# A change to a kernel

A Trainium2 kernel in raw Bass. Each change is traced through the code before it is run; then its result is given, and at the end why.

## The inputs

From the reference program:

~~~python
D_MODEL = 2048
BATCH = 1
SEQ = 256
DEPTH = 1
N_MEM = 256
D_MIX = D_MODEL
GROUP_W = D_MIX // 4
GLA_HEADS = 4
GLA_DV = GROUP_W // GLA_HEADS
GLA_DK = GLA_DV // 2
GLA_QK = GLA_HEADS * GLA_DK
GLA_V = GLA_HEADS * GLA_DV
GLA_RANK = 16
GLA_GATE_NORM = 16.0
GLA_CHUNK = 64
FNET_GROUPS = 4
FNET_CH = GROUP_W // FNET_GROUPS
HY_W = GROUP_W
HY_ORDER = 2
HY_BANDS = 16
HY_EMB = 2 * HY_BANDS + 1
HY_FFN = 64
HY_DECAY_SLOW = -math.log(1e-2) / 1.5
HY_DECAY_FAST = -math.log(1e-2) / 0.3
SC_W = GROUP_W
SHORT_W = 3
IN_SPLITS = (GLA_QK, GLA_QK, GLA_V, GLA_V, 2 * GLA_RANK, GROUP_W, 3 * HY_W, 3 * SC_W)
D_IN = 2 * GLA_QK + 2 * GLA_V + 2 * GLA_RANK + GROUP_W + 3 * HY_W + 3 * SC_W
XA_HEADS = 4
XA_HD = D_MODEL // XA_HEADS
D_FF = ((8 * D_MODEL // 3 + 255) // 256) * 256
EPS = 1e-6
DEPTH_2 = 2
CHUNK = 64
Q_BLOCK = 128
N_A = DEPTH_2 // 2
N_B = DEPTH_2 - N_A
CONV_E = D_MODEL
CONV_WIDTH = 31
DIFF_HEADS = 8
DIFF_HEAD_DIM = 128
DIFF_V = DIFF_HEADS * 2 * DIFF_HEAD_DIM
def setup_inputs(seed=0):
    out = dict(first_inputs(seed))
    for name, value in second_inputs(seed + 1).items():
        if name != "x":
            out[name + "_2"] = value
    return out
def setup_inputs(seed=0):
    import zlib
    import numpy as np
    out = dict(_drawn_inputs(seed))
    spreads = {}
    factors = {'gla_gk_b': 4.565,
     'gla_norm_g': 8.0,
     'hy_ffn_b1': 8.0,
     'hy_ffn_b2': 7.66,
     'hy_sin_freq': 8.0,
     'grp_norm_g': 3.203,
     'mem_norm_g': 8.0,
     'a_norm_g_2': 4.831,
     'a_dw_b_2': 2.892,
     'a_ln_g_2': 6.014,
     'a_ln_b_2': 6.394,
     'kv_norm_g_2': 5.857,
     'k_norm_g_2': 8.0,
     'b_norm_g_2': 6.071,
     'b_q_norm_g_2': 8.0,
     'b_subln_g_2': 8.0}
    for name, (base, spread) in spreads.items():
        noise = np.random.default_rng([zlib.crc32(name.encode()), seed]).standard_normal(out[name].shape)
        drawn = base * np.exp(spread * noise) if base else spread * noise
        out[name] = __import__('jax').numpy.asarray(drawn.astype(out[name].dtype))
    for name, factor in factors.items():
        out[name] = (out[name] * factor).astype(out[name].dtype)
    return out
~~~

## The kernel

This version passes the check below. Parts that the changes do not touch are left out, as marked.

~~~python
import math
from collections import deque
import numpy as np
import concourse.bass as bass
from concourse import mybir
F32 = mybir.dt.float32
F32R = mybir.dt.float32r
U32 = mybir.dt.uint32
AF = mybir.ActivationFunctionType
AL = mybir.AluOpType
AX = mybir.AxisListType
P = 128
T = 256
D = 2048
# ... lines 15 to 17 left out
CW = 31
LAM_INIT = 0.8 - 0.6 * math.exp(-0.3)
# ... lines 20 to 28 left out
class Queue:
# ... lines 30 to 44 left out
    def dma(self, line, out, in_, *after):
        self.wait(*after)
        line[1] += 16
        self.todo.append(lambda e: e.dma_start(out, in_).then_inc(line[0], 16))
        return line[0], line[1]
# ... lines 50 to 60 left out
        self.ap, self.read = ap, None
def build_program(nc, I, C, out, upto=99, dbg=None):
    base = (nc.sbuf_base + 31) // 32 * 32
    def at(name, kb, shape, dt=F32):
        return nc.alloc_sbuf_tensor_at(name, [P] + shape, dt, offset=base + int(kb * KB))
# ... lines 66 to 69 left out
    pe, act, dve, pool, sp = (Queue(sem(f"s_{n}")) for n in ("pe", "act", "dve", "pool", "sp"))
    X = at("X", 0, [2, D])
    Ahi, Alo = at("Ahi", 16, [16, T], F32R), at("Alo", 32, [16, T], F32R)
    RAW = at("RAW", 48, [4, 2048])
    WHI, WLO = at("WHI", 80, [4, 1024], F32R), at("WLO", 96, [4, 1024], F32R)
    IDN = at("IDN", 112, [128])
    ONE = at("ONE", 112.5, [128])
# ... lines 77 to 80 left out
    AR = 122
    banks = [nc.alloc_psum_tensor(f"ps{i}", [P, 512], F32) for i in range(8)]
    gemm_banks = deque([(Bank(banks[0]), Bank(banks[1])), (Bank(banks[2]), Bank(banks[3]))])
    pa = deque([Bank(banks[4]), Bank(banks[5])])
    pb = deque([Bank(banks[6]), Bank(banks[7])])
    def take(ring):
        b = ring.popleft()
        ring.append(b)
        return b
    def copy_a(o, i, *after, scale=1.0, func=AF.Copy, bias=None, acc=None):
        kw = {} if bias is None else {"bias": bias}
        if acc is not None:
            kw["accum_out"] = acc
        return act(lambda e: e.activation(o, i, func, scale=scale, **kw), *after)
    def copy_v(o, i, *after):
        return dve(lambda e: e.tensor_copy(o, i), *after)
    def tt(o, a, b, op, *after, q=None):
        return (q or dve)(lambda e: e.tensor_tensor(o, a, b, op), *after)
    def ts(o, a, s1, op0, s2, op1, *after, q=None):
        if op1 is None:
            return (q or dve)(lambda e: e.tensor_scalar(o, a, s1, None, op0), *after)
        return (q or dve)(lambda e: e.tensor_scalar(o, a, s1, s2, op0, op1), *after)
    def stt(o, a, s, b, op0, op1, *after):
        return dve(lambda e: e.scalar_tensor_tensor(out=o, in0=a, scalar=s, in1=b, op0=op0, op1=op1), *after)
    def mm(o, l, r, start, stop, *after, signal=False):
        return pe(lambda e: e.matmul(o, l, r, start=start, stop=stop, skip_group_check=True), *after, signal=signal)
# ... lines 107 to 110 left out
    def line(name):
        return [sem(name), 0]
# ... lines 113 to 118 left out
    t_one = pool(lambda e: e.memset(ONE[:, :], 1.0))
# ... lines 120 to 135 left out
    t_msk = pool.dma(line("d_msk"), MSK[:, :], C["masks"])
    b = take(pa)
    t = tr(b.ap[:, 0:48], GRAW[0:48, 0, :], t_id, signal=True, n=48)
    b.read = t_gn = copy_v(GC[:, 0, 0:48], b.ap[:, 0:48], t)
    t_late = {}
    def turn_gains():
        for g0 in (0, 3):
            b = take(pa)
            for g in range(g0, g0 + 3):
                t = tr(b.ap[:, (g - g0) * 128:(g - g0 + 1) * 128], GRAW[:, g, :], t_id, t_g, z0, b.read, signal=g == g0 + 2)
# ... lines 146 to 148 left out
            else:
                b.read = t_late["gc"] = copy_v(GC[:, 3:6, :], b.ap[:, 0:384].rearrange("p (g c) -> p g c", c=128), t)
    where = {name: (g, r) for name, _, _, g, r in GAINS}
    def gain(name, k=0):
        g, r = where[name]
        return GC[:, g, r + k:r + k + 1]
    def tap(j, kt):
        r = j * 16 + kt
        return GC[:, 2 + r // 128, r % 128:r % 128 + 1]
    chunks = []
    def plan(name, c0, w, r0=0, kt=16, n=1, order=None):
        W = I[name]
        W = W[0] if len(W.shape) == 3 else W
        for i in range(n):
            chunks.append((W, c0 + i * w, w, r0, kt, order or list(range(0, kt, 4 if w == 512 else 16))))
# ... lines 164 to 170 left out
    for a, b in ((0, 6), (6, 11)):
# ... lines 172 to 174 left out
        plan("w_down", 0, 512, r0=a * 512, kt=(b - a) * 4, n=4)
# ... lines 176 to 182 left out
    plan("b_w_out_2", 0, 512, n=4)
    pieces, halves = [], []
    for W, c0, w, r0, kt, order in chunks:
        per = 4 if w == 512 else 16
        for k in order:
            src = W[r0 + k * P:r0 + (k + per) * P, c0:c0 + w].rearrange("(k p) c -> p k c", p=P)
            ks = 2 if w == 512 else 16
            for h in range(per // ks):
                halves.append((len(pieces), h * ks * w, ks, w))
# ... lines 192 to 198 stand in the diff
            return
        state["dma"] += 1
        src, per, w = pieces[n]
        dst = RAW[:, n % 4, 0:per * w].rearrange("p (k c) -> p k c", c=w)
        landed[n] = sp.dma(lines[n % 4], dst, src, taken.get(n - 4))
    for _ in range(4):
        load_piece()
    def split_half():
        h = state["split"]
        if h >= len(halves):
            return
        state["split"] += 1
# ... lines 211 to 214 left out
        on_pool = state["pool"]
        lo_at[h] = tt(lo, raw, f(hi), AL.subtract, landed[n], hi_at[h], used.get(h - 4), q=pool if on_pool else dve)
# ... lines 217 to 219 left out
    bg = deque()
    def chunk(xT, ready, consume):
        _, _, w, _, kt, order = chunks[state["chunk"]]
        state["chunk"] += 1
        xhi, xlo = xT
        pair = take(gemm_banks)
        k = 0
        seq = [k0 + j for k0 in order for j in range(4 if w == 512 else 16)]
        while k < kt:
            while state["split"] <= min(state["half"] + 3, len(halves) - 1):
                split_half()
            h = state["half"]
            state["half"] += 1
            ks = halves[h][2]
            hi, lo = (s[:, h % 4, 0:ks * w].rearrange("p (k c) -> p k c", c=w) for s in (WHI, WLO))
            for j in range(ks):
                kk = seq[k + j]
                while kk not in ready:
                    bg.popleft()()
                for t in range(2):
                    o = pair[t].ap[:, 0:w]
                    s = slice(t * P, (t + 1) * P)
                    mm(o, xhi[:, kk, s], hi[:, j, :], k + j == 0, False, hi_at[h], lo_at[h], ready[kk],
                       pair[t].read if k + j == 0 else None)
                    mm(o, xhi[:, kk, s], lo[:, j, :], False, False)
# ... lines 245 to 251 stand in the diff
            b.read = None
        reads = consume([b.ap[:, 0:w] for b in pair], last)
        for b in pair:
            b.read = reads
        return last
    def drain():
        while bg:
            bg.popleft()()
    stat = [8]
    def cols(n):
        if stat[0] + n > 256:
            stat[0] = 8
        stat[0] += n
        return ST[:, stat[0] - n:stat[0]]
    def rstd(ss, width, after):
        n = ss.shape[-1]
        r = cols(n)
        t = ts(r, ss, 1.0 / width, AL.mult, EPS, AL.add, after, q=pool)
        return r, pool(lambda e: e.tensor_tensor(r, r, HALF[:, 0:n], AL.pow), t, t_half)
    def squares(src, junk, ready, free=None):
        ss = cols(2)
        toks = [copy_a(junk[:, t, :], src[:, t, :], ready, free, func=AF.Square, acc=ss[:, t:t + 1]) for t in range(2)]
        r, t = rstd(ss, D, toks)
        return r, t, toks
    def to_T(src, dst, kts, g, ready, free=None, tag=None):
        hi, lo = dst
        done = {}
        for k0 in range(kts[0], kts[1], 2):
            b = take(pa)
            for k in (k0, k0 + 1):
                for t in range(2):
                    o = (k - k0) * T + t * P
                    last = tr(b.ap[:, o:o + P], src(t, k), t_id, ready, b.read, signal=(k > k0 and t == 1))
            if g is None:
                o, i = hi[:, k0:k0 + 2, :], b.ap[:, :].rearrange("p (k c) -> p k c", c=T)
                th = copy_a(o, i, last, free)
                tl = tt(lo[:, k0:k0 + 2, :], i, f(o), AL.subtract, last, th, free)
                done[k0] = done[k0 + 1] = [th, tl]
            else:
                i = [b.ap[:, j * T:(j + 1) * T] for j in range(2)]
                th = [copy_a(hi[:, k0 + j, :], i[j], last, free, t_late.get("gc"), t_gn, scale=g(k0 + j)) for j in range(2)]
                for j in range(2):
                    k = k0 + j
                    done[k] = stt(lo[:, k, :], i[j], g(k), f(hi[:, k, :]), AL.mult, AL.subtract, last, th, free)
            b.read = [done[k0], done[k0 + 1]]
# ... lines 297 to 300 left out
    def add_x(i, xready, S=None):
        def consume(ps, t):
            c = slice(i * 512, (i + 1) * 512)
            r = [tt(X[:, h, c], ps[h], X[:, h, c], AL.add, t, xready) for h in range(2)]
            if S is None:
                return r
            if i == 0:
                S["ss"] = cols(8)
            q = [copy_a(ps[h], X[:, h, c], r[h], func=AF.Square, acc=S["ss"][:, 4 * h + i:4 * h + i + 1]) for h in range(2)]
            if "dst" in S:
                for k in (4 * i, 4 * i + 2):
                    bg.append(lambda k=k: S["T"].update(to_T(nat(X), S["dst"], (k, k + 2), S["gain"], r, S["free"])))
            if i == 3:
                ss = cols(2)
                a = dve(lambda e: e.tensor_reduce(ss, S["ss"].rearrange("p (h c) -> p h c", c=4), AX.X, AL.add), q)
# ... lines 316 to 319 left out
    l_dbg = line("d_dbg") if dbg else None
    def dump(name, ap, *after):
        if dbg and name in dbg:
            dumps.append(sp.dma(l_dbg, dbg[name], ap, *after))
# ... lines 324 to 329 left out
    IDF = at("IDF", AR + 44, [4, T])
    CC = at("CC", AR + 48, [2, 128])
    ALT = at("ALT", AR + 49, [2, 128])
    HX = at("HX", AR + 50, [2, 2, 512])
    U = at("U", AR + 58, [2, 512])
    UP = at("UP", AR + 62, [2, 512])
    UN = at("UN", AR + 66, [2, 512])
    CWB = at("CWB", AR + 70, [3, 512])
    Y = at("Y", AR + 76, [4, 512])
    hT = to_T(nat(X), A, (0, 16), lambda k: gain("norm", k), t_x)
# ... lines 340 to 345 stand in the diff
    W1 = at("W1", AR + 50, [64])
    W2 = at("W2", AR + 50.25, [64])
    FT = at("FT", AR + 50.5, [T])
    S1 = at("S1", AR + 51.5, [T])
    S2 = at("S2", AR + 52.5, [T])
    S3 = at("S3", AR + 53.5, [T])
    W3 = at("W3", AR + 26, [2048])
    DEC = at("DEC", AR + 58, [1024])
    WIN = at("WIN", AR + 62, [1024])
    HF = at("HF", AR + 66, [2, 1024])
    ED = at("ED", AR + 74, [2, 1024])
    t_f = pool.dma(l_f, W1[0:33, :], I["hy_ffn_w1"][0])
    t_f = pool.dma(l_f, W2[0:64, :], I["hy_ffn_w2"][0])
    t_f = pool.dma(l_f, FT[0:33, :], C["feats"])
    t_w3 = pool.dma(line("d_hw3"), W3[0:64, :], I["hy_ffn_w3"][0])
# ... lines 361 to 364 left out
    f_state = {}
    def sine(ps, bias, o, after):
        a = ts(o, ps, bias, AL.add, HFQ, AL.mult, after, t_gc)
        k = ts(S3[0:64, :], o, 1.0 / (2 * math.pi), AL.mult, MAGIC, AL.add, a)
        k = ts(S3[0:64, :], S3[0:64, :], -MAGIC, AL.add, None, None, k)
        for c in (C1, C2, C3):
            a = stt(o, S3[0:64, :], -c, o, AL.mult, AL.add, k, a)
        a = ts(o, o, 3.1415925, AL.min, -3.1415925, AL.max, a)
        return copy_a(o, o, a, func=AF.Sin)
    def filt1():
        b = take(pa)
        t = mm(b.ap[0:64, 0:T], W1[0:33, :], FT[0:33, :], True, True, t_f, b.read, signal=True)
        f_state["h1"] = b.read = sine(b.ap[0:64, 0:T], HB1, S1[0:64, :], t)
    def filt2():
# ... lines 379 to 385 stand in the diff
            dec = I["hy_decay"].flatten()[o * 1024:(o + 1) * 1024].partition_broadcast(P)
            td = pool.dma(l_dec, DEC[:, :], dec, free, t_gc)
            ta = copy_a(DEC[:, :], DEC[:, :], td, func=AF.Abs)
            sk = pool.dma(l_sk, TMP[0:1, 0:512], I["hy_skip"][0, o:o + 1, :], f_state.get("skip"))
            tf = []
            for t in range(2):
                tw = copy_a(WIN[:, :], DEC[:, :], ta, tf, t_c, free, func=AF.Exp, scale=ALT[:, t, 64:65])
                for half in range(2):
                    b = take(pa)
                    tm = mm(b.ap[:, :], S2[0:64, t * P:(t + 1) * P],
                            W3[0:64, o * 1024 + half * 512:o * 1024 + (half + 1) * 512], True, True,
                            f_state["h2"], t_w3, b.read, signal=True)
                    b.read = tt(HF[:, t, half * 512:(half + 1) * 512], b.ap[:, :], WIN[:, half * 512:(half + 1) * 512],
# ... lines 399 to 402 left out
            for t in range(2):
                te.append(tt(ED[:, t, 0:512], HF[:, t, 0:512], HF[:, t, 512:1024], AL.add, tz, free))
                te.append(tt(ED[:, t, 512:1024], HF[:, t, 0:512], HF[:, t, 512:1024], AL.subtract, tz, free))
            ts_ = tt(ED[0:1, 0, 0:512], ED[0:1, 0, 0:512], TMP[0:1, 0:512], AL.add, te, sk)
            f_state["skip"] = ts_
            f_state["ed"] = te + [ts_]
            f_state["reads"] = []
        return go
    def filt4(o, j):
        def go():
            b = take(pa)
            for t in range(2):
# ... lines 415 to 419 left out
                if j == 2:
                    lhs = FD2[:, t, :]
                last = mm(b.ap[:, :], lhs, rhs, t == 0, t == 1, f_state["ed"], t_c, t_l, b.read, signal=t == 1)
            b.read = copy_a(HS[:, o, j, :], b.ap[:, :], last, mix_free)
            f_state["free"] = [last]
            f_state[o, j] = b.read
        return go
    FD2 = at("FD2", AR + 54.5, [2, 128])
    FD4 = at("FD4", AR + 55.5, [2, 128])
# ... lines 429 to 435 stand in the diff
    l_u, l_cw = line("d_u"), line("d_cw")
    m = {"conv": None, "edge": None}
    def shift(ready):
        e0 = dve(lambda e: e.memset(UP[0:1, 0, :], 0.0), m["conv"], m["filt"])
        e1 = dve(lambda e: e.memset(UN[:, 1, :], 0.0), m["conv"], m["filt"])
        pool.dma(l_u, UP[1:P, :, :], U[0:P - 1, :, :], ready, m["conv"], m["filt"])
        pool.dma(l_u, UP[0:1, 1, :], U[P - 1:P, 0, :])
        pool.dma(l_u, UN[0:P - 1, 0, :], U[1:P, 0, :], e1)
        pool.dma(l_u, UN[P - 1:P, 0, :], U[0:1, 1, :])
        return e0, pool.dma(l_u, UN[0:P - 1, 1, :], U[1:P, 1, :])
    def short(dst, edges, ready, w_ready):
# ... lines 447 to 449 left out
        a = tt(dst, U[:, :, :], wb(1), AL.mult, ready, w_ready)
        b = tt(UP[:, :, :], UP[:, :, :], wb(0), AL.mult, tu, w_ready, e0)
        c = tt(UN[:, :, :], UN[:, :, :], wb(2), AL.mult, tu, w_ready)
        a = tt(dst, dst, UP[:, :, :], AL.add, a, b)
        a = tt(dst, dst, UN[:, :, :], AL.add, a, c)
        m["conv"] = a
        return a
    def load_cw(src, c0):
        w = src[0, :, c0:c0 + 512].partition_broadcast(P)
        return pool.dma(l_cw, CWB[:, :, :], w, m["conv"], m["filt"])
    def mixslice(i):
        return MIX[:, :, i * 512:(i + 1) * 512]
    def hy_consume(i):
        def consume(ps, t):
            m["filt"] = m["filt"] or f_state["done"]
            dst = mixslice(2) if i == 0 else HX[:, i - 1, :, :]
            w_ready = load_cw(I["hy_conv_w"], i * 512)
            reads = [copy_a(U[:, h, :], ps[h], t, m["conv"], m["filt"], scale=r1[:, h:h + 1]) for h in range(2)]
            edges = shift(reads)
            def later():
                m["hy", i] = short(dst, edges, reads, w_ready)
            bg.extend([lambda: None, later])
# ... lines 472 to 474 left out
    def finish_filters():
        f_state["done"] = [f_state[1, 4], f_state["free"]]
    bg.append(finish_filters)
    def group_norm(buf, k, ready):
        ss = cols(2)
        toks = [copy_a(TMP[:, h * 512:(h + 1) * 512], buf[:, h, :], ready, m.get("tmp"), func=AF.Square, acc=ss[:, h:h + 1])
# ... lines 481 to 483 left out
        m["g", k] = [ts(buf[:, h, :], buf[:, h, :], r[:, h:h + 1], AL.mult, None, None, t, toks) for h in range(2)]
    def long_conv(src, o, gate, ready, key):
        s = {}
        def spectrum(a):
            def go():
                br, bi = (take(pa), take(pa)) if a == 0 else (take(pb), take(pb))
                for b, j in ((br, a), (bi, 2 + a)):
                    for t in range(2):
                        last = mm(b.ap[:, :], FD[:, t, j * 128:(j + 1) * 128], src[:, t, :], t == 0, t == 1, t_c,
# ... lines 493 to 508 left out
        def back(t):
# ... lines 510 to 543 left out
    def sc_h(ps, t):
# ... lines 545 to 547 left out
        def later():
# ... lines 549 to 557 left out
    def fnet(ps, t):
        r = [copy_a(FU[:, h, :], ps[h], t, m["h1"], scale=r1[:, h:h + 1]) for h in range(2)]
        def part(g):
            def go():
# ... lines 562 to 565 left out
                for s in range(2):
                    last = mm(b.ap[:, :], FU[:, s, g * 128:(g + 1) * 128], FC[:, s, :], s == 0, s == 1, r, t_c, b.read,
                              signal=s == 1)
# ... lines 569 to 585 left out
        bg.extend(part(g) for g in range(4))
# ... lines 587 to 606 left out
    def gla_qk(ps, t):
        drain()
        free = [m["conv"], m["scd"], m["h1"], m["g", 2], m["g", 3]]
# ... lines 610 to 615 left out
        def later():
            for i, dst in ((0, QT), (1, KT_)):
# ... lines 618 to 622 left out
                b.read = g_["qk", i] = copy_a(dst[:, :, :], b.ap[:, :].rearrange("p (a c) -> p a c", c=T), last, free,
                                              scale=0.125 if i == 0 else 1.0)
# ... lines 625 to 627 left out
    def gla_lr(ps, t):
        r = [ts(LR[:, h, :], ps[h], r1[:, h:h + 1], AL.mult, None, None, t, g_["free"]) for h in range(2)]
        def later():
            b = take(pa)
            for d in range(2):
                for s in range(2):
                    last = tr(b.ap[0:16, d * T + s * P:d * T + (s + 1) * P], LR[:, s, d * 16:(d + 1) * 16], r, b.read,
                              signal=(d == 1 and s == 1))
# ... lines 636 to 642 left out
    def gates(d):
# ... lines 644 to 649 left out
        for p_ in range(2):
            s = slice(p_ * T, (p_ + 1) * T)
            bias = gain("gkb", 2 * d + p_)
# ... lines 653 to 656 left out
        b.read = a
# ... lines 658 to 702 left out
        b.read = g_["kn", d] = copy_v(KN[d][:, :], b.ap[:, :], last, g_["free"])
        sc = SCF if d == 0 else SCB
        g_["z", d] = dve(lambda e: e.memset(sc[:, :], 0.0), g_["free"])
    def gla_scores(d):
# ... lines 707 to 709 left out
        for par in range(2):
            b = take(pa)
            r = slice(par * 64, par * 64 + 64)
            for h in (par, 2 + par):
                for c in range(4):
# ... lines 715 to 717 left out
                    last = mm(b.ap[o, n:n + 64], KS[d][r, src], QS[d][r, src], True, True, g_["qs", d], g_["ks", d], b.read,
                              signal=(h == 2 + par and c == 3))
            dst = ch(sc[:, par * T:(par + 1) * T])
            b.read = dve(lambda e, dst=dst, b=b: e.copy_predicated(dst, mask, ch(b.ap[:, 0:T])), last, g_["z", d], t_msk)
            g_["sc", d].append(b.read)
    def gla_states(d):
# ... lines 724 to 726 left out
        for par in range(2):
            for h in range(4):
                for i, c in enumerate(order):
                    if c % 2 == par:
                        r, o = slice(par * 64, par * 64 + 64), slice((h % 2) * 64, (h % 2) * 64 + 64)
                        n = (h // 2) * T + (i // 2) * P
                        last = mm(bs[par].ap[o, n:n + P], KN[d][r, (c // 2) * T + h * 64:(c // 2) * T + (h + 1) * 64],
                                  VV[r, c // 2, h * 128:(h + 1) * 128], True, True, g_["kn", d], g_["v"], bs[par].read,
                                  signal=(h == 3))
# ... lines 736 to 747 left out
    def gla_out(s):
        b = take(pb)
        groups = [[], []]
        for h in range(4):
            for c in (2 * s, 2 * s + 1):
                half = slice((c % 2) * 64, (c % 2) * 64 + 64)
# ... lines 754 to 764 left out
        for terms in groups:
            for i, (c, o, l, r) in enumerate(terms):
                last = mm(o, l, r, c not in begun, False, last if i == 0 else None, g_["sc", 0], g_["sc", 1], g_["qe", 0],
                          g_["qe", 1], [g_["S", d, p_] for d in range(2) for p_ in range(2)], b.read,
                          signal=(i == len(terms) - 1))
# ... lines 770 to 775 left out
        r, t3 = rstd(ss, 128, t2)
        rb = r.unsqueeze(2).to_broadcast([P, 4, 128])
        b.read = tt(sq.rearrange("p (h c) -> p h c", c=128), b.ap[:, :].rearrange("p (h c) -> p h c", c=128), rb,
                    AL.mult, t3, last)
# ... lines 780 to 785 left out
    if dbg:
        drain()
# ... lines 788 to 795 left out
    bg.extend(mix_T(k) for k in (0, 2, 4, 6))
# ... lines 797 to 816 left out
    bg.extend(mem_T(k) for k in range(0, 16, 2))
# ... lines 818 to 824 left out
    def nat_T(ps, t, dst, k0, rs, rt, free):
        r = [copy_a(NT[:, h, :], ps[h], t, a_.get("nt"), rt, scale=rs[:, h:h + 1]) for h in range(2)]
        def later():
# ... lines 828 to 844 left out
    bg.extend(x_T(k) for k in range(0, 16, 2))
    for i in range(4):
        chunk(B, memT, lambda ps, t, i=i: nat_T(ps, t, XK, 4 * i, a_["rm"], a_["rmt"], xk_free))
# ... lines 848 to 853 left out
    SC = 512 ** -0.5
# ... lines 855 to 857 left out
    def attend(h):
        s = {}
        def scores():
            b = take(pa)
            q = [a_["nt_out", 4 * h], a_["nt_out", 4 * h + 2]]
            for t in range(2):
                for j in range(4):
                    last = mm(b.ap[:, t * T:(t + 1) * T], QX[:, 4 * h + j, t * P:(t + 1) * P], XK[:, 4 * h + j, :],
                              j == 0, j == 3, q, [a_["xk", k] for k in range(0, 16, 2)], b.read,
                              signal=(t == 1 and j == 3))
            mx, sm = cols(2), cols(2)
            t1 = dve(lambda e: e.tensor_reduce(mx, b.ap[:, :].rearrange("p (t c) -> p t c", c=T), AX.X, AL.max), last)
            t2 = ts(mx, mx, -SC, AL.mult, None, None, t1)
            es = [copy_a(EX[:, t * T:(t + 1) * T], b.ap[:, t * T:(t + 1) * T], t2, last, a_.get("ex"), m_tmp, func=AF.Exp,
                         scale=SC, bias=mx[:, t:t + 1], acc=sm[:, t:t + 1]) for t in range(2)]
            b.read = es
            t3 = dve(lambda e: e.reciprocal(sm, sm), es)
# ... lines 875 to 884 left out
        def outp(q):
            def go():
                b = take(pb)
                for j in range(2):
                    jj = 2 * q + j
                    for mt in range(2):
                        last = mm(b.ap[:, j * T:(j + 1) * T], XV[:, mt, h * 512 + jj * P:h * 512 + (jj + 1) * P],
                                  PT[:, mt * T:(mt + 1) * T], mt == 0, mt == 1, s["pT"], a_["v"], b.read,
                                  signal=(j == 1 and mt == 1))
                k0 = 4 * h + 2 * q
# ... lines 895 to 910 left out
    if dbg:
        drain()
    dump("x2", X[:, :, :], x_ready)
# ... lines 914 to 917 left out
    t_fa = tt(FA[:, :], GC[:, 1, 56:72], GC[:, 0, 64:80], AL.mult, t_gc, q_done)
    s_ = {"down": xo_done, "ac": None, "gt": None}
    for a, b_ in ((0, 6), (6, 11)):
        ffT = {}
        for i in range(a, b_):
            def gate(ps, t):
                s_["g"] = [copy_a(GT[:, h, :], ps[h], t, s_["gt"], xo_done, S3_["rt"], func=AF.Silu,
                                  scale=S3_["r"][:, h:h + 1]) for h in range(2)]
                return s_["g"]
            def up(ps, t, i=i, a=a, ffT=ffT):
                r = [stt(AC[:, h, :], ps[h], S3_["r"][:, h:h + 1], GT[:, h, :], AL.mult, AL.mult, t, s_["g"], s_["ac"],
                         xo_done) for h in range(2)]
                s_["gt"] = r
                def later():
                    k0 = 4 * (i - a)
                    d = to_T(lambda t, k: AC[:, t, (k - k0) * P:(k - k0 + 1) * P], (Fhi, Flo), (k0, k0 + 4), None, r,
                             s_["down"])
                    ffT.update(d)
                    s_["ac"] = [d[k0], d[k0 + 2]]
                bg.append(later)
                return r
            gu_done = chunk(A, hT, gate)
            gu_done = chunk(A, hT, up)
        if a == 6:
            hT = {}
            S4_ = {"dst": A, "gain": lambda k: FA[:, k:k + 1], "free": [gu_done, t_fa], "T": hT}
        for i in range(4):
            s_["down"] = chunk((Fhi, Flo), ffT, add_x(i, x_ready, S4_ if a == 6 else None))
        x_ready = (dve.sem, dve.count)
    x_ready = S4_["rt"]
    dump("x3", X[:, :, :], x_ready)
    FG = at("FG", AR + 50, [D])
    t_fg = pool.dma(line("d_fg"), FG[:, :], I["final_norm_g"].partition_broadcast(P), s_["down"], s_["ac"], s_["gt"])
    while bg:
        bg.popleft()()
    xT3 = [hT[k] for k in range(16)]
    x1 = [stt(X[:, t, :], X[:, t, :], S4_["r"][:, t:t + 1], FG[:, :], AL.mult, AL.mult, x_ready, t_fg, xT3) for t in range(2)]
    ra, tra, n_ = squares(X, XF, x1)
    tra = tt(ra, ra, S4_["r"], AL.mult, tra)
    dump("x4", X[:, :, :], x1, n_)
    PAD = CW - 1
    YT = at("YT", AR, [16, T + PAD])
    CV = at("CV", AR + 18, [16, T])
    ZT = at("ZT", AR + 34, [16, T])
    TA, TB = at("TA", AR + 50, [2, 512]), at("TB", AR + 54, [2, 512])
    MU, RS = at("MU", AR + 58, [T]), at("RS", AR + 59, [T])
    SQ = at("SQ", AR + 60, [4, T])
    Chi, Clo = at("Chi", AR, [16, T], F32R), at("Clo", AR + 64, [16, T], F32R)
    c_ = {"tb": x1, "cv": {}, "ta": x1, "acc": {}}
    zpad = dve(lambda e: e.memset(YT[:, :, 0:PAD], 0.0), s_["down"])
# ... lines 968 to 979 stand in the diff
            for q in range(2):
                b = take(pa)
                for k in range(2):
                    for s in range(2):
                        last = tr(b.ap[:, k * T + s * P:k * T + (s + 1) * P], TB[:, s, (2 * q + k) * P:(2 * q + k + 1) * P],
                                  r, b.read, signal=(k == 1 and s == 1))
                t = copy_a(dst[:, k0 + 2 * q:k0 + 2 * q + 2, off:off + T], b.ap[:, :].rearrange("p (k c) -> p k c", c=T),
                           last, free)
                b.read = c_[key, k0 + 2 * q] = c_[key, k0 + 2 * q + 1] = t
            c_["tb"] = last
        return later
    for i in range(4):
        def ca(ps, t):
            c_["a"] = [copy_a(TA[:, h, :], ps[h], t, c_["ta"], tra, scale=ra[:, h:h + 1]) for h in range(2)]
            return c_["a"]
        def cb(ps, t, i=i):
            r = [copy_a(TB[:, h, :], ps[h], t, c_["tb"], func=AF.Sigmoid, scale=ra[:, h:h + 1]) for h in range(2)]
# ... lines 997 to 1004 stand in the diff
    def zc(i):
        def consume(ps, t):
            r = [copy_a(TB[:, h, :], ps[h], t, c_["tb"], func=AF.Silu, scale=ra[:, h:h + 1]) for h in range(2)]
            bg.appendleft(nat_T2(ZT, 4 * i, r, "z", 0, s_["down"]))
            return r
        return consume
    def mean(kt):
        if kt == 0:
            c_["mb"] = take(pb)
        b = c_["mb"]
        last = mm(b.ap[:, 0:T], ONE[:, :], CV[:, kt, :], kt == 0, kt == 15, c_["acc", kt], t_one, b.read if kt == 0 else None,
                  signal=kt == 15)
        if kt == 15:
            b.read = c_["mu"] = ts(MU[:, :], b.ap[:, 0:T], 1.0 / D, AL.mult, None, None, last, n_)
    SQS = [SQ[:, 0:2, :], SQ[:, 2:4, :]]
    def centre(q):
        def go():
            k = slice(2 * q, 2 * q + 2)
            c_["xc", q] = tt(CV[:, k, :], CV[:, k, :], MU[:, :].unsqueeze(1).to_broadcast([P, 2, T]), AL.subtract, c_["mu"])
            c_["sqd", q] = copy_a(SQS[q % 2], CV[:, k, :], c_["xc", q], c_.get(("sq", q - 2)), func=AF.Square)
        return go
    def spread(q):
        def go():
            if q == 0:
                c_["vb"] = take(pb)
            for j in range(2):
                last = mm(c_["vb"].ap[:, 0:T], ONE[:, :], SQS[q % 2][:, j, :], q == 0 and j == 0, q == 7 and j == 1,
                          c_["sqd", q], c_["vb"].read if q == 0 else None, signal=j == 1)
            c_["sq", q] = last
            if q == 7:
                v = ts(MU[:, :], c_["vb"].ap[:, 0:T], 1.0 / D, AL.mult, EPS, AL.add, last, [c_["xc", j] for j in range(8)])
                c_["vb"].read = v
                t = copy_a(RS[:, :], MU[:, :], v, n_, func=AF.Sqrt)
                y = dve(lambda e: e.reciprocal(RS[:, :], RS[:, :]), t)
                t = tt(SQ[:, 0, :], RS[:, :], RS[:, :], AL.mult, y, c_["sq", 6], last)
                t = tt(SQ[:, 0, :], SQ[:, 0, :], MU[:, :], AL.mult, t)
                t = ts(SQ[:, 0, :], SQ[:, 0, :], -0.5, AL.mult, 1.5, AL.add, t)
                c_["rs"] = tt(RS[:, :], RS[:, :], SQ[:, 0, :], AL.mult, t)
        return go
    def scale_act(q):
        def go():
            k = slice(2 * q, 2 * q + 2)
            t = tt(CV[:, k, :], CV[:, k, :], RS[:, :].unsqueeze(1).to_broadcast([P, 2, T]), AL.mult, c_["rs"],
                   c_["sqd", q])
            for kt in (2 * q, 2 * q + 1):
                c_["s", kt] = copy_a(CV[:, kt, :], CV[:, kt, :], t, func=AF.Silu, scale=gain("lng", kt), bias=gain("lnb", kt))
        return go
    yT = {}
    def finish(k):
        def go():
            s = slice(k, k + 2)
            w = tt(CV[:, s, :], CV[:, s, :], ZT[:, s, :], AL.mult, c_["s", k], c_["s", k + 1], c_["z", k])
            th = copy_a(Chi[:, s, :], CV[:, s, :], w, [c_["acc", kt] for kt in range(16)])
            yT[k] = yT[k + 1] = tt(Clo[:, s, :], CV[:, s, :], f(Chi[:, s, :]), AL.subtract, w, th, n_)
        return go
    for kt in range(12):
        bg_mean = lambda kt=kt: mean(kt)
        bg.append(bg_mean)
    state["rate"] = 1
    bg.extend([lambda: mean(12), lambda: mean(13), lambda: mean(14), lambda: mean(15)])
# ... lines 1065 to 1069 left out
    bg.extend(scale_act(q) for q in range(8))
    for i in range(4):
        if i == 2:
            state["rate"] = 2
        z_done = chunk(A, hT, zc(i))
    state["rate"] = 1
    state["pool"] = False
    bg.extend(finish(k) for k in range(0, 16, 2))
    kvT = {}
    S5_ = {"dst": A, "gain": lambda k: gain("kvn", k), "free": z_done, "T": kvT}
    for i in range(4):
        co_done = chunk((Chi, Clo), yT, add_x(i, [x1, n_], S5_))
    x_ready = S5_["rt"]
    rd, trd = S5_["r"], S5_["rt"]
    if dbg:
        drain()
    dump("x5", X[:, :, :], x_ready)
    XD = at("XD", AR + 64, [2, D])
    Dhi, Dlo = at("Dhi", AR, [16, T], F32R), at("Dlo", AR + 16, [16, T], F32R)
    DKT, DV = at("DKT", AR + 32, [16, T]), at("DV", AR + 48, [2, D])
    ND = at("ND", AR + 80, [2, 512])
    DQT, DZ = at("DQT", 16, [16, T]), at("DZ", 32, [2, D])
    LP = at("LP", AR + 80, [4, 128])
    last_s = [c_["s", kt] for kt in range(16)] + [c_["tb"]]
    bT = {}
# ... lines 1095 to 1114 stand in the diff
            for h in range(2):
                q = copy_a(ND[:, h, :], ps[h], t, d_["nd"], trd, func=AF.Square, scale=rd[:, h:h + 1])
                o = ss[:, 4 * h:4 * h + 4]
                sq.append(dve(lambda e, h=h, o=o: e.tensor_reduce(o, ND[:, h, :].rearrange("p (g c) -> p g c", c=128),
                                                               AX.X, AL.add), q))
            r, tr_ = rstd(ss, 128, sq)
            for h in range(2):
                o = r[:, 4 * h:4 * h + 4]
                tr_ = ts(o, o, rd[:, h:h + 1], AL.mult, None, None, tr_)
                rb = r[:, 4 * h:4 * h + 4].unsqueeze(2).to_broadcast([P, 4, 128])
                mult.append(tt(ND[:, h, :].rearrange("p (g c) -> p g c", c=128), ps[h].rearrange("p (g c) -> p g c", c=128),
                               rb, AL.mult, tr_, sq, t))
            def later():
                for q in range(2):
                    b = take(pa)
                    for k in range(2):
                        for s in range(2):
                            last = tr(b.ap[:, k * T + s * P:k * T + (s + 1) * P],
                                      ND[:, s, (2 * q + k) * P:(2 * q + k + 1) * P], mult, b.read,
                                      signal=(k == 1 and s == 1))
                    b.read = d_[key, k0 // 2 + q] = ts(dst[:, k0 + 2 * q:k0 + 2 * q + 2, :],
# ... lines 1136 to 1142 stand in the diff
        chunk(A, kvT, head_T(DKT, 4 * i, "kn", 1.0, [last_s, co_done], "k"))
    for i in range(4):
        def dv(ps, t, i=i):
            d_["v"] = [copy_a(DV[:, h, i * 512:(i + 1) * 512], ps[h], t, last_s, co_done, scale=rd[:, h:h + 1])
# ... lines 1147 to 1155 stand in the diff
    def diff(h, t):
        nk = P * (t + 1)
        s = {}
        def scores():
            b = take(pa)
            for mp in range(2):
                last = mm(b.ap[:, mp * nk:(mp + 1) * nk], DQT[:, 2 * h + mp, t * P:(t + 1) * P], DKT[:, 2 * h + mp, 0:nk],
                          True, True, d_["q", h], d_["k", h], b.read, signal=mp == 1)
            v = b.ap[:, 0:2 * nk].rearrange("p (m c) -> p m c", m=2)
            e = SM[:, 0:2 * nk].rearrange("p (m c) -> p m c", m=2)
            mask = MSK[:, 128:256].unsqueeze(1).to_broadcast([P, 2, P])
            t0 = [tt(e[:, :, nk - P:nk], v[:, :, nk - P:nk], mask, AL.add, last, d_["sm"], t_msk)]
            if t == 1:
                t0.append(copy_v(e[:, :, 0:P], v[:, :, 0:P], last, d_["sm"]))
            b.read = t0
            mx, sm = cols(2), cols(2)
            t1 = dve(lambda en: en.tensor_reduce(mx, e, AX.X, AL.max), t0)
            t2 = ts(mx, mx, -1.0, AL.mult, None, None, t1)
# ... lines 1174 to 1180 stand in the diff
        def turn():
            b = take(pa)
            for c in range(t + 1):
                last = tr(b.ap[:, c * P:(c + 1) * P], PD[:, c * P:(c + 1) * P], s["p"], b.read, signal=c == t)
            d_["pd"] = last
            b.read = s["pT"] = copy_a(PDT[:, 0:nk], b.ap[:, 0:nk], last, d_["pdt"])
        def outp():
            b = take(pb)
            for c in range(t + 1):
                last = mm(b.ap[:, 0:T], PDT[:, c * P:(c + 1) * P], DV[:, c, h * T:(h + 1) * T], c == 0, c == t, s["pT"],
                          d_["v"], b.read, signal=c == t)
            d_["pdt"] = last
            ss = cols(1)
            o = XD[:, t, h * T:(h + 1) * T]
            q = copy_a(o, b.ap[:, 0:T], last, xd_free, func=AF.Square, acc=ss)
            r, t2 = rstd(ss, T, q)
            b.read = d_["o", h, t] = ts(o, b.ap[:, 0:T], r[:, 0:1], AL.mult, None, None, t2, q)
        return scores, turn, outp
    sg = cols(2)
    t_sg = ts(sg, GC[:, 1, 47:49], 1.0 - LAM_INIT, AL.mult, None, None, t_gc)
    Ohi, Olo = at("Ohi", AR + 32, [16, T], F32R), at("Olo", 16, [16, T], F32R)
    oT = {}
    def gated(h):
        def go():
            s = slice(h * T, (h + 1) * T)
            g = [tt(XD[:, t, s], XD[:, t, s], DZ[:, t, s], AL.mult, d_["o", h, t], d_["z", h // 2][t]) for t in range(2)]
            d_["g", h] = g
        return go
    def out_T(h):
        def go():
# ... lines 1211 to 1222 stand in the diff
                                 scale=rd[:, h:h + 1]) for h in range(2)]
            for h in (2 * i, 2 * i + 1):
                bg.extend([gated(h), out_T(h)])
            return d_["z", i]
        dz_done = chunk((Dhi, Dlo), bT, dz)
    l_out = line("d_out")
    for i in range(4):
        def fin(ps, t, i=i):
            s = slice(i * 512, (i + 1) * 512)
            r = []
            for h in range(2):
                r.append(tt(X[:, h, s], ps[h], X[:, h, s], AL.add, t, x_ready))
                d_["out"] = sp.dma(l_out, out[0, h * P:(h + 1) * P, s], X[:, h, s], r[h])
            return r
        chunk((Ohi, Olo), oT, fin)
    sp.wait(d_["out"])
# ... lines 1239 to 1294 left out
def kernel(**inputs):
# ... lines 1296 to 1300 left out
    arrays, I, C = {}, {}, {}
    for name in _INS:
        a = _np.ascontiguousarray(inputs[name])
        arrays[f"in_{name}"] = a
        I[name] = nc.dram_tensor(f"in_{name}", a.shape, _mybir.dt.from_np(a.dtype), kind="ExternalInput").ap()
    for name, a in constants().items():
        arrays[f"c_{name}"] = a
        C[name] = nc.dram_tensor(f"c_{name}", a.shape, _mybir.dt.from_np(a.dtype), kind="ExternalInput").ap()
# ... lines 1309 to 1312 left out
~~~

## The check

Each version is built for the chip and then run in the instruction-level simulator with its race detector on. The run must end, and the outputs must be finite and agree with the reference within bounds. A version can fail by a data race, a semaphore race, a deadlock, NaN or inf, wrong values, a read of memory that it has not written, or a refusal by the build. The simulator fills memory that was never written with NaN and refuses most reads of bytes that still belong to an earlier tile.

## Change 1, to the kernel above

~~~diff
--- before.py
+++ after.py
@@ -192,7 +192,7 @@
             pieces.append((src, per, w))
     lines = [line(f"d_w{i}") for i in range(4)]
     landed, taken, hi_at, lo_at, used = {}, {}, {}, {}, {}
-    state = {"dma": 0, "split": 0, "half": 0, "chunk": 0, "pool": False, "rate": 1}
+    state = {"dma": 0, "split": 0, "half": 0, "chunk": 0, "pool": False, "rate": 1, "due": 0}
     def load_piece():
         n = state["dma"]
         if n >= len(pieces):
@@ -245,7 +245,9 @@
                     last = mm(o, xlo[:, kk, s], hi[:, j, :], False, k + j == kt - 1, signal=(j == ks - 1 and t == 1))
             used[h] = last
             k += ks
-            for _ in range(state["rate"]):
+            state["due"] += state["rate"]
+            while state["due"] >= 1:
+                state["due"] -= 1
                 if bg:
                     bg.popleft()()
         for b in pair:
@@ -340,6 +342,18 @@
     r1, tr1, mix_free = squares(X, MIX, t_x)
     turn_gains()
     t_gc = t_late["gc"]
+    LP, LAM = at("LP", AR + 60, [4, 128]), at("LAM", AR + 84.5, [8])
+    lam = cols(4)
+    t = pool.dma(line("d_lp"), LP[0:1, :, :], I["b_lambda_2"])
+    t = tt(LP[0:1, 0:4:2, :], LP[0:1, 0:4:2, :], LP[0:1, 1:4:2, :], AL.mult, t)
+    t_lp = t = dve(lambda e: e.tensor_reduce(lam[0:1, 0:2], LP[0:1, 0:4:2, :], AX.X, AL.add), t)
+    t = copy_a(lam[0:1, 0:2], lam[0:1, 0:2], t, func=AF.Exp)
+    t = tt(lam[0:1, 2:3], lam[0:1, 0:1], lam[0:1, 1:2], AL.subtract, t)
+    t_lam1 = ts(lam[0:1, 3:4], lam[0:1, 2:3], LAM_INIT, AL.add, None, None, t)
+    def spread_lambda():
+        b = take(pa)
+        t = mm(b.ap[:, 0:1], ONE[0:1, :], lam[0:1, 3:4], True, True, t_lam1, t_one, b.read, signal=True)
+        b.read = t_late["lam"] = ts(LAM[:, 0:1], b.ap[:, 0:1], -1.0, AL.mult, None, None, t)
     for o, c in ((FD, "fd"), (FC, "fc"), (IDF, "idf"), (CC, "cc"), (ALT, "alt")):
         t_c = pool.dma(l_c, o[:, :, :], C[c])
     l_f, l_dec, l_sk = line("d_f"), line("d_dec"), line("d_sk")
@@ -379,7 +393,7 @@
         b = take(pa)
         t = mm(b.ap[0:64, 0:T], W2[0:64, :], S1[0:64, :], True, True, f_state["h1"], b.read, signal=True)
         f_state["h2"] = b.read = sine(b.ap[0:64, 0:T], HB2, S2[0:64, :], t)
-        f_state["free"] = [t_gc]
+        f_state["free"] = [t_gc, t_lp]
     def filt3(o):
         def go():
             free = f_state["free"]
@@ -429,7 +443,7 @@
     l_fd = line("d_fd")
     pool.dma(l_fd, FD2[:, :, :], C["fd2"])
     t_l = pool.dma(l_fd, FD4[:, :, :], C["fd4"])
-    bg.extend([filt1, lambda: None, filt2, lambda: None])
+    bg.extend([filt1, lambda: None, spread_lambda, filt2, lambda: None, lambda: None])
     for o in range(2):
         bg.extend([filt3(o), lambda: None])
         bg.extend(filt4(o, j) for j in range(5))
@@ -968,12 +982,14 @@
     state["pool"] = True
     def conv(kt, j0, j1):
         def go():
-            if j0 == 0:
-                c_["acc", kt] = ts(CV[:, kt, :], YT[:, kt, 0:T], tap(0, kt), AL.mult, gain("dwb", kt), AL.add,
-                                   c_["y", kt], zpad, t_gc, s_["down"])
-            for j in range(max(j0, 1), j1):
-                c_["acc", kt] = stt(CV[:, kt, :], YT[:, kt, j:j + T], tap(j, kt), CV[:, kt, :], AL.mult, AL.add,
-                                    c_["acc", kt])
+            for j in range(j0, j1):
+                for k in (kt, kt + 1):
+                    if j == 0:
+                        c_["acc", k] = copy_a(CV[:, k, :], YT[:, k, 0:T], c_["y", k], zpad, t_gc, s_["down"],
+                                              func=AF.Identity, scale=tap(0, k), bias=gain("dwb", k))
+                    else:
+                        c_["acc", k] = stt(CV[:, k, :], YT[:, k, j:j + T], tap(j, k), CV[:, k, :], AL.mult, AL.add,
+                                           c_["acc", k])
         return go
     def nat_T2(dst, k0, r, key, off, free):
         def later():
@@ -997,8 +1013,8 @@
             y = [tt(TB[:, h, :], TB[:, h, :], TA[:, h, :], AL.mult, r[h], c_["a"]) for h in range(2)]
             c_["ta"] = y
             bg.appendleft(nat_T2(YT, 4 * i, y, "y", PAD, s_["down"]))
-            for kt in range(4 * i, 4 * i + 4):
-                bg.extend([conv(kt, 0, 8), conv(kt, 8, 16), conv(kt, 16, 24), conv(kt, 24, CW)])
+            for kt in (4 * i, 4 * i + 2):
+                bg.extend(conv(kt, j, min(j + 4, CW)) for j in range(0, CW, 4))
             return r
         chunk(A, hT, ca)
         chunk(A, hT, cb)
@@ -1095,20 +1111,7 @@
     bg.extend((lambda k=k: bT.update(to_T(nat(X), (Dhi, Dlo), (k, k + 2), lambda k: gain("bn", k), x_ready, co_done)))
               for k in range(0, 16, 2))
     d_ = {"nd": co_done}
-    l_lp = line("d_lp")
-    t = pool.dma(l_lp, LP[0:1, :, :], I["b_lambda_2"], last_s, co_done)
-    t = tt(LP[0:1, 0:4:2, :], LP[0:1, 0:4:2, :], LP[0:1, 1:4:2, :], AL.mult, t)
-    lam = cols(4)
-    t = dve(lambda e: e.tensor_reduce(lam[0:1, 0:2], LP[0:1, 0:4:2, :], AX.X, AL.add), t)
-    d_["nd"] = t
-    t = copy_a(lam[0:1, 0:2], lam[0:1, 0:2], t, func=AF.Exp)
-    t = tt(lam[0:1, 2:3], lam[0:1, 0:1], lam[0:1, 1:2], AL.subtract, t)
-    t = ts(lam[0:1, 3:4], lam[0:1, 2:3], LAM_INIT, AL.add, None, None, t)
-    b = take(pa)
-    t = mm(b.ap[:, 0:1], ONE[0:1, :], lam[0:1, 3:4], True, True, t, b.read, signal=True)
-    LAM = at("LAM", AR + 84, [8])
-    b.read = t_lam = ts(LAM[:, 0:1], b.ap[:, 0:1], -1.0, AL.mult, None, None, t)
-    def head_T(dst, k0, gname, scale, free, key):
+    def head_T(dst, k0, gname, scale, free, key, then=None):
         def consume(ps, t):
             sq, mult = [], []
             ss = cols(8)
@@ -1136,7 +1139,9 @@
                                                        b.ap[:, :].rearrange("p (k c) -> p k c", c=T), gain(gname),
                                                        AL.mult, scale, AL.mult, last, free)
                 d_["nd"] = last
-            bg.append(later)
+            bg.extend([lambda: None, lambda: None, later])
+            if then:
+                then()
             return mult
         return consume
     for i in range(4):
@@ -1147,9 +1152,6 @@
                        for h in range(2)]
             return d_["v"]
         dkv_done = chunk(A, kvT, dv)
-    for i in range(4):
-        chunk((Dhi, Dlo), bT, head_T(DQT, 4 * i, "qn", 128 ** -0.5, dkv_done, "q"))
-    drain()
     SM, PD, PDT = TMP[:, 0:512], TMP[:, 512:768], TMP[:, 768:1024]
     d_["sm"] = d_["pd"] = d_["pdt"] = [a_["ex"], a_["pt"]]
     xd_free = co_done
@@ -1174,7 +1176,7 @@
             es = [copy_a(e[:, mp, :], e[:, mp, :], t2, func=AF.Exp, bias=mx[:, mp:mp + 1], acc=sm[:, mp:mp + 1])
                   for mp in range(2)]
             t3 = dve(lambda en: en.reciprocal(sm, sm), es)
-            t4 = tt(sm[:, 1:2], sm[:, 1:2], LAM[:, 0:1], AL.mult, t3, t_lam)
+            t4 = tt(sm[:, 1:2], sm[:, 1:2], LAM[:, 0:1], AL.mult, t3, t_late["lam"])
             p1 = ts(e[:, 1, :], e[:, 1, :], sm[:, 1:2], AL.mult, None, None, t4)
             s["p"] = stt(PD[:, 0:nk], e[:, 0, :], sm[:, 0:1], e[:, 1, :], AL.mult, AL.add, p1, d_["pd"])
             d_["sm"] = s["p"]
@@ -1211,12 +1213,17 @@
             oT.update(to_T(nat(XD), (Ohi, Olo), (2 * h, 2 * h + 2), lambda k: sg[:, k % 2:k % 2 + 1], [d_["g", h], t_sg],
                            d_["o", h, 1]))
         return go
-    jobs = [diff(h, t) for h in range(8) for t in range(2)]
-    for i in range(len(jobs) + 2):
-        for back, stage in ((2, 2), (1, 1), (0, 0)):
-            if 0 <= i - back < len(jobs):
-                bg.append(jobs[i - back][stage])
-    state["rate"] = 2
+    def attend2(i):
+        jobs = [diff(h, t) for h in (2 * i, 2 * i + 1) for t in range(2)]
+        for n in range(len(jobs) + 2):
+            for back in (2, 1, 0):
+                if 0 <= n - back < len(jobs):
+                    bg.append(jobs[n - back][back])
+            if n in (0, len(jobs)):
+                bg.append(lambda: None)
+    for i in range(4):
+        chunk((Dhi, Dlo), bT, head_T(DQT, 4 * i, "qn", 128 ** -0.5, dkv_done, "q", lambda i=i: attend2(i)))
+        state["rate"] = 1.5
     for i in range(4):
         def dz(ps, t, i=i):
             d_["z", i] = [copy_a(DZ[:, h, i * 512:(i + 1) * 512], ps[h], t, dkv_done, func=AF.Silu,
~~~

### Trace

1. Hunks, in order.
- `state` gains `"due": 0`.
- The pop loop in `chunk` becomes an accumulator, so fractional rates work.
- The lambda block moves to the front: `LP` at AR+60, `LAM` at AR+84.5, four `ST` columns, one `pa` bank in `spread_lambda`, and line `d_lp`.
- `f_state["free"]` gains `t_lp`.
- The first `bg` list grows from 4 to 6 entries.
- `conv` handles two `kt` at a time, and tap 0 moves from the Vector queue to `copy_a`. The queueing of the convs changes to match.
- The old lambda block goes, and `head_T` gains `then` and puts two empty entries before `later`.
- The Q chunks and the `drain()` before `SM` go.
- The final expression waits on `t_late["lam"]`.
- `attend2(i)` replaces the global job list. The Q chunks now run after `diff` is defined, at rate 1 for i=0 and 1.5 afterwards.

2. The accumulator. With rate 1, `due` goes 0, 1, 0 and gives one pop per half. With rate 2 it gives two pops. With rate 1.5 the pops per half run 1, 2, 1, 2, and so on. A 512-wide chunk with kt=16 has ks=2 and so 8 halves, giving 12 pops with `due` back at 0. The old behaviour is kept for whole rates.

3. Early lambda. `LP` covers AR+60 to AR+62, inside `DEC` (AR+58, 4 KiB) and `U`. Is `DEC` loaded over it too early? `filt3` takes `free = f_state["free"]`, which now holds `t_lp`, the reduce that last reads `LP`. That closes the later side. On the earlier side, the `LP` DMA carries no wait. Who last used AR+60 is on left-out lines (the place of `GRAW` and `MIX`), so nothing is concluded from it.

4. `lam` occupies `ST` columns 12 to 15: stat starts at 8, and `squares` takes 2+2. The chain runs multiply, reduce, Exp, subtract, add, each step waiting on the token before it. The matmul waits `t_lam1` and `t_one`; `LAM` is written after it and published as `t_late["lam"]`. The third background entry runs it, long before `diff` looks it up. The operands are fp32 in SBUF with output in PSUM, which is legal. Whether anything between reuses AR+84.5 is on left-out lines.

5. Names. `LP = at("LP", AR + 80, [4, 128])` stands above the removed block and stays, so the name "LP" is allocated twice. The Python rebinding is harmless, because all uses of the first come earlier. Whether the builder objects to a repeated name is not shown, so it stays a small open risk.

6. The `ST` ring after `rd`. K `head_T` takes 4×16=64, `sg` takes 2, Q takes 64 and `diff` takes 16×6=96. The total is 226, below the 248 columns even with a few wasted at the wrap. `rd` and `sg` are not overwritten.

7. Conv. For kt=0, j=0, the activation reads `YT[:, k, 0:T]`, waiting `c_["y", k]`, `zpad`, `t_gc` and `s_["down"]`, and writes `CV`. The first `stt` waits that token in `c_["acc", k]`. `nat_T2` is put in with `appendleft`, so both `y` keys exist. Ranges 0-4, 4-8, up to 28-31 cover all 31 taps. `finish` waits every final `acc`, and each of those follows the ScalarE read through its chain. No gap appears here.

8. `head_T` keeps one shared buffer, `ND`. `consume` writes it after waiting `d_["nd"]`, and `later` transposes it and only then sets `d_["nd"] = last`. The token therefore protects `ND` only if `later` of chunk i is emitted before `consume` of chunk i+1. Does the background queue still guarantee that?

9. K chunks first. Each appends 3 entries and the next chunk pops 8. The eight `bT` entries and the few `kvT` leftovers drain during the first chunk or just after it: at most about 10 entries stand ahead, and chunk 0 alone pops 8. `later` of K chunk 0 therefore goes out in chunk 1. The V chunks then empty the queue, so it is empty at Q's first consume.

10. Length of `attend2`. There are 4 jobs and n runs 0 to 5. The stages number 1, 2, 3, 3, 2, 1 = 12, plus empty entries at n=0 and n=4, making 14. With None, None, `later`, a Q chunk appends 17 entries, while chunks 1 to 3 pop 12 each.

11. The Q loop by hand:
- consume 0: queue 17, later0 at place 3.
- chunk 1 pops 12: later0 emitted, 5 left. consume 1: queue 22, later1 at place 8.
- chunk 2 pops 12: later1 emitted, 10 left. consume 2: queue 27, later2 at place 13.
- chunk 3 pops 12: ten attention entries and the two Nones. later2 is not emitted.

Could `while kk not in ready` pop more? `bT` is complete by then, so it pops nothing. Its `drain()` was removed, and that one stood after the loop in any case.

12. consume 3 therefore runs with `d_["nd"]` still the transpose token of later1. It issues `copy_a(ND[:, h, :], ps[h], t, d_["nd"], trd, func=AF.Square, ...)`, then the Vector multiplies into `ND`. Chunk 2's normalised heads are still waiting in `ND` for their transposes.

13. The first half of the first `dz` chunk pops later2. Its PE transposes read `ND` and wait only on `mult` of chunk 2 and on `b.read` of a `pa` bank, whose reader was emitted before consume 3. Does anything order them after consume 3's writes? PE issued chunk 3's last matmul before them. That matmul orders the writes after itself, not the writes before the transposes. The architecture overview in the Trainium skill says the engines run in parallel and synchronize only through semaphores. The ScalarE square and Vector multiply of `ND` therefore lie unordered against the PE reads. later3's own transposes read the same bytes after chunk 3's multiplies, which its waits cover.

14. Values would suffer as well: heads 4 and 5 of `DQT` would receive squares, chunk 3's data or a mixture. The result would be finite but wrong. The detector meets the unordered pair during the run, before any output comparison.

15. Remaining place: `Olo` at 16 lies over `DQT`, slice for slice. `out_T(h)` waits `d_["o", h, 1]`, after both row blocks of head h have used `DQT[:, 2h..2h+1]`, and it queues behind all attention entries.

16. Weighing. The `ND` conflict follows from a fixed emission count and occurs in every build: 13 places against 12 pops. The repeated "LP" name and the unseen occupant of AR+60 are only possible faults. The forecast is a data race on `ND` between later2's transposes and consume 3's writes.

Verdict before the run: it fails with a data race (chance of passing: 5 in 100).

### Result

The version read memory that it had not written, or went out of bounds.

~~~text
RuntimeError: Attempt to read data for sbuf tensor LP_149 (id: 106) accessed memory that's uninitialized
~~~

## Trying a fix

The message names an `LP` tensor read before anything wrote it; its two numbers are the builder's labels. `dve(lambda e: e.tensor_reduce(lam[0:1, 0:2], LP[0:1, 0:4:2, :], AX.X, AL.add), t)` looks up `LP` only when the queued lambda is called. By then `LP = at("LP", AR + 80, [4, 128])`, left standing by the change, has rebound the name. The DMA and multiply took their views at once, at AR+60; the reduce reads AR+80, likely unwritten. Step 5 wrongly called the rebinding harmless. Deleting the leftover allocation gives every use the loaded tensor; no other printed rebinding repeats the slip. The `ND` conflict of steps 8 to 13 is also real: `later` must leave before the next `consume`, so its three entries go to the queue's front.

~~~diff
--- before.py
+++ after.py
@@ -1106,5 +1106,4 @@
     ND = at("ND", AR + 80, [2, 512])
     DQT, DZ = at("DQT", 16, [16, T]), at("DZ", 32, [2, D])
-    LP = at("LP", AR + 80, [4, 128])
     last_s = [c_["s", kt] for kt in range(16)] + [c_["tb"]]
     bT = {}
@@ -1140,5 +1139,5 @@
                                                        AL.mult, scale, AL.mult, last, free)
                 d_["nd"] = last
-            bg.extend([lambda: None, lambda: None, later])
+            bg.extendleft([later, lambda: None, lambda: None])
             if then:
                 then()
~~~

The reduce now reads what the multiply wrote at AR+60. `extendleft` reverses its list, so two empty entries and then `later` lead the queue; the next chunk's 8 or 12 pops include it, and `d_["nd"]` is current at each `consume`. The attention entries still follow their own heads, and each entry claims its bank by itself. The remaining risk is an unseen occupant of AR+60 or AR+84.5 during the longer lives of `LP` and `LAM`. A pass is likely. Chance of passing: 77 in 100.

The patched version passed the check.

The run confirms that both hunks together satisfy the check; it was not made on a chip. Deleting the second `LP` cures the uninitialized read. The `extendleft` hunk was not tested alone, and the earlier run stopped before reaching `ND`, so that race rests on the count. The patch keeps both empty entries and gives up no part of the change: `later` only moves ahead of entries already queued. The risk named before the run, an occupant of `AR + 60` or `AR + 84.5`, lies on left-out lines, so only the passing run speaks against it. Of the two tensors only `LAM` lives longer than before the change; `LP` still lives from its DMA to the reduce, at another place.

## Why change 1 failed

The deciding rule is Python's late binding of closure variables, seen in the code: the printed `dma` stores its work with `self.todo.append(lambda e: ...)`, and the message bears out that the compute calls, whose lines are left out, store theirs too. Before the change the old block had the same reduce lambda, but its DMA and multiply used that same last-bound `LP`.

For `ND`, a token protects a buffer only if the reader that sets it is emitted before the next writer looks it up.

A chip would be harmed (not run): the reduce would sum whatever bytes lie at `AR + 80`, giving a wrong lambda to every head.

The trace in hindsight. Step 5 went wrong: "The Python rebinding is harmless, because all uses of the first come earlier." It took the order of the source lines for the order in which names are read. Elsewhere the code guards against this: `lambda e, h=h, o=o:` and `lambda e, dst=dst, b=b:` bind changing names by default arguments, which the `LP` reduce does not do. Step 3 was false in calling `t_lp` "the reduce that last reads `LP`" at `AR + 60`: in the failing version the multiply is the last step of the block to touch those bytes. The wait on `t_lp` still covers the multiply, so its conclusion about `DEC` stands. Step 4 is true of the tokens, but tokens do not say which memory the reduce reads. Step 16 wrongly left the repeated name as a mere possibility, and step 14 wrongly expected the detector to meet the `ND` pair during the run.

The `ND` count of steps 8 to 13 holds on recount: 17 entries, 12 pops, later2 at place 13 of 27. That race is a separate fault that no run displayed, since the uninitialized read stopped the failing version.

To carry over. Wherever a Python name read inside a queued `lambda e:` may be assigned again before the queue runs, by a later line or by the next turn of a loop, check which object it then holds. Slices passed as arguments are taken at once; names inside the lambda are not.
